# A change to a kernel

A Trainium2 kernel in raw Bass. Each change is traced through the code before it is run; then its result is given, and at the end why.

## The inputs

From the reference program:

~~~python
D_MODEL = 2048
BATCH = 1
SEQ = 256
DEPTH = 2
D_MIX = D_MODEL
EPS = 1e-6
SWA_HEAD_DIM = 64
SWA_HEADS = D_MIX // 2 // SWA_HEAD_DIM
SWA_KV_HEADS = 4
SWA_GROUP = SWA_HEADS // SWA_KV_HEADS
SWA_WIDTH = SWA_HEADS * SWA_HEAD_DIM
SWA_KV_WIDTH = SWA_KV_HEADS * SWA_HEAD_DIM
WINDOW = 128
ROT_DIM = SWA_HEAD_DIM // 4
ROPE_THETA = 500000.0
SG_WIDTH = D_MIX // 4
SG_GROUPS = 8
SG_GROUP_DIM = SG_WIDTH // SG_GROUPS
SG_CHUNK = 128
GLA_HEADS = 4
GLA_WIDTH = D_MIX // 4
GLA_DV = GLA_WIDTH // GLA_HEADS
GLA_DK = GLA_DV // 2
GLA_KEY_WIDTH = GLA_HEADS * GLA_DK
GLA_GATE_RANK = 16
GLA_GATE_TAU = 16.0
GLA_CHUNK = 64
IN_SIZES = (SWA_WIDTH, SWA_KV_WIDTH, SWA_KV_WIDTH,
            SG_WIDTH, SG_WIDTH,
            GLA_KEY_WIDTH, GLA_KEY_WIDTH, GLA_WIDTH,
            GLA_GATE_RANK,
            D_MIX)
IN_PROJ_WIDTH = SWA_WIDTH + 2 * SWA_KV_WIDTH + 2 * SG_WIDTH + 2 * GLA_KEY_WIDTH + GLA_WIDTH + GLA_GATE_RANK + D_MIX
CHUNK = 64
Q_BLOCK = 128
HA = 8
HB = 4
def setup_inputs(seed=0):
    out = dict(first_inputs(seed))
    for name, value in second_inputs(seed + 1).items():
        if name != "x":
            out[name + "_2"] = value
    return out
def setup_inputs(seed=0):
    import zlib
    import numpy as np
    out = dict(_drawn_inputs(seed))
    spreads = {}
    factors = {'swa_sinks': 7.861,
     'sg_ln_g': 6.328,
     'sg_ln_b': 8.0,
     'gla_b_gate': 3.141,
     'gla_norm_g': 2.973,
     'attn_norm_2': 3.655,
     'q_a_norm_2': 8.0,
     'kv_a_norm_2': 8.0,
     'lambda_q1_2': 7.929,
     'lambda_q2_2': 3.064,
     'lambda_k2_2': 3.648,
     'diff_subln_2': 5.616,
     'rel_bias_2': 7.268,
     'final_norm_2': 2.797}
    for name, (base, spread) in spreads.items():
        noise = np.random.default_rng([zlib.crc32(name.encode()), seed]).standard_normal(out[name].shape)
        drawn = base * np.exp(spread * noise) if base else spread * noise
        out[name] = __import__('jax').numpy.asarray(drawn.astype(out[name].dtype))
    for name, factor in factors.items():
        out[name] = (out[name] * factor).astype(out[name].dtype)
    return out
~~~

## The kernel

This version passes the check below. Parts that the changes do not touch are left out, as marked.

~~~python
from contextlib import ExitStack
import itertools
import math
import numpy as np
import concourse.bass as bass
from concourse import mybir
F32 = mybir.dt.float32
F32R = mybir.dt.float32r
I32 = mybir.dt.int32
ACT = mybir.ActivationFunctionType
ALU = mybir.AluOpType
AX = mybir.AxisListType
P = 128
TOK = 2
# ... lines 15 to 28 left out
COLS = 512
LINE = 512
HD = 64
QH, KVH = 16, 4
# ... lines 33 to 35 left out
GH, GDK, GDV, RANK = 4, 64, 128, 16
LEVELS = 7
# ... lines 38 to 49 left out
for _name, _n in (("ident", 128), ("inv_freq", HALF), ("ones", 128), ("swa", 256), ("chunk", 256), ("tril", 128),
# ... lines 51 to 53 left out
CONST_W = _at
CONST_FIRST = CONST_COLS["ones"][0]
def constants():
    q = np.arange(P)[:, None]
    k = np.arange(2 * P)[None, :]
    c = np.zeros((P, CONST_W), np.float32)
    def put(name, v):
        a, n = CONST_COLS[name]
        c[:, a:a + n] = v
    put("ident", np.eye(P))
    put("ones", 1.0)
    dist = q + P - k
    put("swa", np.where((dist >= 0) & (dist < P), 0.0, -BIG))
    put("chunk", np.where(k // 64 <= (q + P) // 64, 0.0, -BIG))
    put("tril", (q <= np.arange(P)[None, :]))
    f1 = np.float32(500000.0) ** (-(np.arange(HALF, dtype=np.float32) * np.float32(2.0 / 16)))
    put("inv_freq", f1[None, :])
    f2 = np.float32(10000.0) ** (-np.arange(32, dtype=np.float32) / np.float32(32))
    ang = np.arange(2 * P, dtype=np.float32)[:, None] * f2[None, :]
    lay = lambda v: v.reshape(2, P, 32).transpose(1, 0, 2).reshape(P, 64)
    put("cos2", lay(np.cos(ang.astype(np.float64))))
# ... lines 75 to 81 stand in the diff
        lv.append((s // b == late // b) & (s % b < b // 2))
    levels = np.concatenate([m.astype(np.int32) for m in lv], axis=1)
    slopes = (2.0 ** (-8.0 * (np.arange(4, dtype=np.float32) + 1.0) / 4)).astype(np.float32)
    d2 = np.abs(q + P - k).astype(np.float32)
    ok = k // 64 <= (q + P) // 64
    diff = np.concatenate([np.where(ok, -sl * d2, -BIG).astype(np.float32) for sl in slopes], axis=1)
    return c, levels, diff
def band():
    q, k = np.arange(P)[:, None], np.arange(2 * P)[None, :]
    return np.clip(q - k + 191, 0, REL - 1)
class Tally:
    def __init__(self):
        self.n = {}
    def __call__(self, sem, by=1):
        self.n[sem.name] = self.n.get(sem.name, 0) + by
        return self.n[sem.name]
    def so_far(self, sem):
        return self.n.get(sem.name, 0)
QUARTERS = 4
QC = KC // QUARTERS
def weight_products():
# ... lines 103 to 112 left out
    for l in range(DEPTH):
# ... lines 114 to 120 left out
        for name, k0, cnt in (("oa", 0, 8), ("ob", 8, 4), ("oc", 12, 4)):
# ... lines 122 to 146 left out
        self.groups = [(k, min(per, chunks - k)) for k in range(0, chunks, per)]
    def steps(self):
        tiles, groups = range(self.tiles), range(len(self.groups))
# ... lines 150 to 170 left out
def build(nc, io):
    ctx = ExitStack()
    with ctx:
# ... lines 174 to 192 left out
        K = {n: cst[:, a:a + w] for n, (a, w) in CONST_COLS.items()}
        ident = K["ident"]
# ... lines 195 to 208 left out
        x = sb("x", [P, TOK, D])
        hT_at = cursor[0]
        hT_both = sb("hT_both", [P, KC, 2, 2 * P], F32R)
        hT_hi, hT_lo = hT_both[:, :, 0], hT_both[:, :, 1]
        raw = sb("raw", [P, RAW_SLOTS, GROUP])
        ring_end = cursor[0]
        w_lo = at("w_lo", [P, RAW_SLOTS, GROUP], F32R, ring_end - 4 * RAW_SLOTS * GROUP)
        def blocks(slot, cnt, width):
            return slot[:, 0:cnt * width].rearrange("p (c n) -> p c n", n=width)
        w_hi = sb("w_hi", [P, SPLIT_SLOTS, GROUP], F32R)
        def hi_blocks(slot, cnt, width):
            pitch = (width + 3) // 4 * 4
            return blocks(w_hi[:, slot], cnt, pitch)[:, :, 0:width]
        hf = sb("hf", [P, 2, 2, 2 * P])
        work_at = cursor[0]
        A1 = Area(work_at)
        proj = A1("proj", [P, TOK, W1])
        sinks = A1("sinks", [P, DEPTH, QH])
        gnorm = A1("gnorm", [P, DEPTH, GDV])
        gup = A1("gup", [RANK, DEPTH, GH * GDK])
# ... lines 229 to 235 stand in the diff
        keys2 = [v[:].rearrange("p k n -> p (k n)") for v in (glx, glb)]
        rotation_tmp = [v[:, i, 0:(QH + KVH) * HALF] for v in (glx, glb) for i in range(2)]
        A1g = Area(A1.end)
        probs = A1("probs", [P, 2, COLS + 8])
        probsT = A1("probsT", [P, 2, COLS])
        gle = A1g("gle", [P, 2, 2, 2 * P])
        glf = A1g("glf", [P, 2, 2, 2 * P])
        A1k = Area(A1.end)
        q1T = A1("q1T", [P, QH // 2, 2 * P])
        k1T = A1("k1T", [P, KVH, 2 * P])
        probs_last = A1("probs_last", [P, COLS + 8])
        sgln = hf[:].rearrange("p a c n -> p a (c n)")
        ones_row = q1T[0:1, 0, 0:P]
        gq = A1k("gq", [P, 2, 2, 2 * P])
        gk = A1k("gk", [P, 2, 2 * P])
        qlev = [proj[:, i, C_SV:C_CQ].rearrange("p (v k n) -> p v k n", v=2, k=2) for i in range(2)]
        klev = [proj[:, i, C_K:C_SU].rearrange("p (k n) -> p k n", k=2) for i in range(2)]
        pairs = A1k("pairs", [P, 3, COLS])
        cgT = pairs[0:RANK, 2, 0:2 * P]
        probs_more = proj[:, 1, C_Z + 2 * COLS:C_Z + 3 * COLS + 8]
        raw_more = A1("raw_more", [P, MORE_SLOTS, GROUP])
        w_lo_more = at("w_lo_more", [P, MORE_SLOTS, GROUP], F32R, A1.end - 4 * MORE_SLOTS * GROUP)
# ... lines 258 to 262 left out
        oc = gle[:, :, :, :].rearrange("p a b n -> p (a b n)")
# ... lines 264 to 318 left out
        for area, end in ((A1, nc.sbuf_usable_end), (A2, nc.sbuf_usable_end), (A2m, nc.sbuf_usable_end),
                          (A1k, A1.end), (A2v, kv_at + 4 * 2 * HA * VA)):
            assert area.end <= end, (area.start, area.end, end)
        ps = ctx.enter_context(nc.psum_tensor("ps", [P, 8, COLS], F32))
# ... lines 323 to 325 left out
        class S:
# ... lines 327 to 342 left out
            act_bank_filled = sem("act_bank_filled")
            act_bank_drained = sem("act_bank_drained")
            dve_bank_filled = sem("dve_bank_filled")
# ... lines 346 to 352 left out
            var_ready = sem("var_ready")
            rstd_ready = sem("rstd_ready")
            rotated = sem("rotated")
            neg_max_ready = sem("neg_max_ready")
# ... lines 357 to 363 left out
            gla_padded = sem("gla_padded")
# ... lines 365 to 419 left out
        def plan(*parts, mods=()):
# ... lines 421 to 431 left out
            for step, (_, _, times) in enumerate(steps):
                L = state["L"] + step
                for _ in range(times):
                    if mods:
                        mods_at.setdefault(L, []).append(mod_group(*mods.pop(0)))
                while loaded <= min(step + AHEAD, len(steps) - 1):
                    job, q, _ = steps[loaded]
# ... lines 439 to 455 left out
        def product(name, lhs, **how):
            _, _, _, chunks, col0, ncols, width = shapes[name]
# ... lines 458 to 467 left out
        for l in range(DEPTH):
            parts += [(job, ()) for job in (
# ... lines 470 to 472 left out
                *[product(f"{name}{l}", hT, lhs0=k0, evac="dve") for name, k0 in (("oa", 0), ("ob", 8), ("oc", 12))],
# ... lines 474 to 479 left out
        slots, uses, before = [], [], []
# ... lines 481 to 484 left out
        for G in range(len(loads)):
            count = [count for first, count in changes if first <= G or first == changes[0][0]][-1]
            s = slots[-1] + 1 if G and slots[-1] + 1 < count else 0
            before.append(last_use.get(s))
            uses.append(uses[last_use[s]] + 1 if s in last_use else 1)
            slots.append(s)
            last_use[s] = G
        def raw_at(G):
            s = slots[G]
            return raw[:, s] if s < RAW_SLOTS else raw_more[:, s - RAW_SLOTS]
        def raw_pair_at(G):
            s = slots[G]
            v = raw[:, s:s + 2] if s < RAW_SLOTS else raw_more[:, s - RAW_SLOTS:s - RAW_SLOTS + 2]
            return v.rearrange("p s n -> p (s n)")
        def lo_at(G):
            s = slots[G]
            return w_lo[:, s] if s < RAW_SLOTS else w_lo_more[:, s - RAW_SLOTS]
        def landed(eng, G):
            eng.wait_ge(raw_landed[slots[G]], 16 * uses[G])
        def each_group(jobs_):
# ... lines 505 to 510 stand in the diff
                at.setdefault(L, []).append((jobs[name], first + b))
        def after(name, *steps):
            return [jobs[name].L + k for k in steps]
        for name in ("ina0", "in1", "c20"):
            lead(name, *after(name, 0), at=lead_first)
        lead("ina0", *after("ina0", 0), first=1)
        lead("in1", *after("in1", 0, 5, 8, 11, 14, 17, 20), first=1)
        lead("c20", *after("c20", 0, 1, 2, 3, 4, 5, 6), first=1)
        for q, name in enumerate(("inb0", "inc0", "ind0")):
            lead(name, *after(name, -2, -1), first=2 * q + 2)
        for l in range(DEPTH):
            lead(f"out{l}", *after(f"out{l}", -5, -4, -3, -2, -1, 0, 3, 4))
            lead(f"uqn{l}", *after(f"uqn{l}", -3, -2))
            lead(f"oa{l}", *after(f"oa{l}", -4, -3, -2, -1))
            lead(f"ob{l}", *after(f"ob{l}", -4, -3), first=4)
            lead(f"oc{l}", *after(f"oc{l}", -4, -3), first=6)
            lead(f"up{l}0", *after(f"up{l}0", -4, -3, -2, -1, 0, 1, 2, 3))
        lead("c21", *after("c21", -4, -3, -2, -1, 1, 2, 3, 4))
        led = {job.name for at in (lead_first, lead_at) for steps in at.values() for job, _ in steps}
        y_at = {L: (l, k) for l in range(DEPTH) for k, L in enumerate(after(f"out{l}", -9, -5, 1))}
# ... lines 531 to 555 left out
        def take(steps, k):
            for _ in range(k):
                next(steps)
        def finish(steps):
            for _ in steps:
# ... lines 561 to 586 left out
        class Mixer:
# ... lines 588 to 596 left out
            def e(self, g):
                t, hs = self.groups[g]
                width = (t + 1) * P + (1 if self is swa else 0)
# ... lines 600 to 606 left out
        def repeat(ap, times):
            return ap.unsqueeze(1).broadcast_to([ap.shape[0], times, ap.shape[-1]])
# ... lines 609 to 622 left out
        swa = Mixer(QH, HD, HD ** -0.5, (probs[:, 0], probs[:, 1], probs_more, probs_last), probsT, halved=True)
        swa.half_q = lambda h: q1T[:, h // 2]
        swa.half_k = lambda h: k1T[:, h // (QH // KVH)]
        swa.v = lambda h, kk: proj[:, kk, C_V + (h // 4) * HD:C_V + (h // 4 + 1) * HD]
        swa.prep = head_pairs(proj, C_Q, P, P, QH // 2, q1T)
        swa.prep += [([(0, P, flat(k1T[:, h:h + 2]))], [keys2[t][:, (h + a) * P:(h + a + 1) * P] for a in range(2) for t in range(TOK)])
                     for h in range(0, KVH, 2)]
        swa.masks = lambda t, hs: [(0, len(hs), repeat(K["swa"][:, (1 - t) * P:], len(hs)))]
        swa.out = lambda t, hs: proj[:, t, C_Q:C_Q + QH * HD].rearrange("p (h d) -> p h d", d=HD)[:, hs[0]:hs[-1] + 1:2]
# ... lines 632 to 641 left out
        mla.masks = lambda t, hs: [(0, len(hs), repeat(K["chunk"][:, (1 - t) * P:], len(hs)))]
# ... lines 643 to 660 left out
        def halves_of(v, lev):
            b = v.rearrange("p k (b n) -> p (k b) n", n=2 ** lev)
            return b[:, :, 0:2 ** lev // 2], b[:, :, 2 ** lev // 2:]
        def early(v, lev, all_of_it=False):
            if lev > LEVELS:
                return v[:, :, 0:P]
            return v if all_of_it else halves_of(v, lev)[0]
        GLA_SLOTS = 3 + LEVELS + 1 + 3
# ... lines 669 to 692 left out
        def x_complete(eng, l, half):
            if half == 1:
                eng.wait_ge(S.dve_evacuated, jobs[f"oc{l}"].E + 4)
            elif l:
# ... lines 697 to 700 left out
        def _(sp):
# ... lines 702 to 717 left out
        def _(pool):
# ... lines 719 to 724 left out
            pool.memset(minus_half[:], -0.5).then_inc(S.pool_step, 1)
            pool.wait_ge(S.pool_step, 1)
            pool.dma_start(stat[:, 32:34].bitcast(I32), io["positions"]).then_inc(S.positions_landed, 16)
            rsqrt(2)
            pool.wait_ge(S.group_multiplied, jobs["ind0"].L)
            for dst, src in ((cst[:, CONST_FIRST:], io["const"][:, CONST_FIRST:]), (cols2[:], io["cols2"]),
                             (sinks[:], io["swa_sinks"].partition_broadcast(P)),
                             (gnorm[:], io["gla_norm_g"].partition_broadcast(P)),
                             (gup[:], io["gla_w_gate_up"].rearrange("l r n -> r l n")),
                             (levels[:], io["levels"])):
                pool.dma_start(dst, src).then_inc(S.small_landed, 16)
            for l in range(DEPTH):
                if l:
                    rsqrt(1, 1)
                    pool.wait_ge(S.rstd_ready, n.so_far(S.var_ready))
                    pool.wait_ge(S.x_ready, 4 * l)
                pool.wait_ge(S.lhs_ready, KC // 2 * (2 * l + 1))
                pool.dma_start(sgln[:, 0], io["sg_ln_g"][l].partition_broadcast(P)).then_inc(S.norm_rows_landed, 16)
                pool.dma_start(sgln[:, 1], io["sg_ln_b"][l].partition_broadcast(P)).then_inc(S.norm_rows_landed, 16)
                if l == 0:
# ... lines 745 to 750 stand in the diff
                rsqrt(1, 0)
                if l == 0:
                    rsqrt(1, 1)
                    rsqrt(1, 0)
                else:
                    rsqrt(1, 1)
            for l in range(DEPTH):
                x_complete(pool, l, 0)
                pool.dma_start(lam4[:], io["lambdas"][l].partition_broadcast(P)).then_inc(S.rows_landed, 16)
                pool.dma_start(bias_d[:], io["diff_bias"].rearrange("p (h k) -> p h k", h=4)).then_inc(S.rows_landed, 16)
                rsqrt(2)
                rsqrt(4, 4)
                pool.wait_ge(S.mla_done, l + 1)
                pool.dma_start(bias_c[:], io["rel"][l]).then_inc(S.rows_landed, 16)
                pool.dma_start(subln[:], io["diff_subln_2"][l].partition_broadcast(P)).then_inc(S.rows_landed, 16)
                rsqrt(8)
                rsqrt(2)
            pool.wait_ge(S.group_multiplied, jobs["down11"].L + 2 * len(jobs["down11"].groups))
            pool.dma_start(frow[:], io["final_norm_2"].partition_broadcast(P)).then_inc(S.rows_landed, 16)
            rsqrt(1, 0)
            rsqrt(1, 1)
        @block.scalar
        def _(act):
            n = Tally()
            def link(ins):
                ins.then_inc(S.act_step, 1)
                act.wait_ge(S.act_step, n(S.act_step))
# ... lines 778 to 794 left out
            def evacuate(job, i):
# ... lines 796 to 820 left out
                for t in range(TOK):
# ... lines 822 to 826 left out
                    elif kind == "uqr":
                        dst = qr[:, t]
                    elif kind == "uv":
# ... lines 830 to 837 left out
            def split_bank(dst, b, scale=None, bias=None, layer=None):
                act.wait_ge(S.act_bank_filled, n(S.act_bank_filled))
# ... lines 840 to 844 left out
                src = ps[:, 6 + (n.so_far(S.act_bank_filled) - 1) % 2]
                if scale is None:
                    act.activation(hf[:, u % 2].rearrange("p c n -> p (c n)"), src, ACT.Copy).then_inc(S.act_bank_drained, 1)
                    act.wait_ge(S.act_bank_drained, n.so_far(S.act_bank_filled))
                else:
                    for c in range(2):
# ... lines 851 to 854 left out
                        a.then_inc(S.act_bank_drained if c else S.act_step, 1)
                    act.wait_ge(S.act_step, n(S.act_step))
                    act.wait_ge(S.act_bank_drained, n.so_far(S.act_bank_filled))
# ... lines 858 to 899 left out
            def x_squares(t):
                for half in range(2):
                    act.wait_ge(S.x_ready, 2 * t + half + 1)
                    act.activation(q1T[:, 0:4].rearrange("p h n -> p (h n)"), x[:, t, half * GROUP:(half + 1) * GROUP],
                                   ACT.Square, accum_out=stat[:, 16 + 4 * t + half:17 + 4 * t + half]
# ... lines 905 to 912 left out
            def split(job, b):
# ... lines 914 to 916 left out
                elif job.kind == "c2":
# ... lines 918 to 920 left out
                elif job.kind == "uqn":
                    split_bank(cT_hi, b, cols2[:, l, 32:36])
                elif job.kind == "up":
# ... lines 924 to 928 left out
            def wide():
                prev = None
                for job, i, j, L, splits in ahead(order):
# ... lines 932 to 938 left out
                    elif job.tail > 1 and i == job.tiles - 1 and j >= len(job.groups) - TOK:
# ... lines 940 to 973 left out
            def bank_copy(dst, width=COLS, scale=1.0):
                parts_copy([(0, dst.shape[0], dst)], width, scale)
            def parts_copy(parts, width=COLS, scale=1.0):
                act.wait_ge(S.act_bank_filled, n(S.act_bank_filled))
                b = 6 + (n.so_far(S.act_bank_filled) - 1) % 2
# ... lines 979 to 983 left out
                a.then_inc(S.act_bank_drained, 1)
            def attention(m, l):
# ... lines 986 to 989 left out
                if m.halved:
                    for s in range(0, len(m.groups) + 2, 2):
                        for g in m.joined(s - 2):
                            bank_copy(m.turned(g))
# ... lines 994 to 998 left out
                for s in range(len(m.groups) + m.lags[l]):
                    g = s - m.lags[l] + 1
                    if 0 <= g < len(m.groups):
                        bank_copy(m.probsT[:, g % 2])
# ... lines 1003 to 1005 left out
            def exponentials(m, g):
                hs, r = m.groups[g][1], g % 4
                act.wait_ge(S.neg_max_ready, n(S.neg_max_ready))
                for j in range(len(hs)):
                    e = m.e(g)[:, j]
                    a = act.activation(e, e, ACT.Exp, bias=smax[:, r, j:j + 1], accum_out=ssum[:, r, j:j + 1])
                    if j < len(hs) - 1:
                        link(a)
                a.then_inc(S.probs_ready, 1)
            f = lambda ap: ap.rearrange("p k n -> p (k n)")
            def gla(l):
                bank_copy(cgT, 2 * P)
                parts_copy([(0, GDK, gq[0:GDK, 0]), (GDK, P, gq[GDK:P, 1])], scale=GDK ** -0.5)
                yield
                bank_copy(gk[:].rearrange("p k n -> p (k n)"))
                act.wait_ge(S.gla_logits, l + 1)
                link(act.activation(f(gle[:, 0]), f(gle[:, 0]), ACT.Exp, scale=-1.0))
                act.activation(f(gle[:, 0]), f(gle[:, 0]), ACT.Ln, bias=K["ones"][:, 0:1]).then_inc(S.gla_ln, 1)
                yield
                yield
                for lev in range(1, LEVELS + 2):
                    act.wait_ge(S.gla_dist, n(S.gla_dist))
                    if lev >= 3:
# ... lines 1029 to 1036 stand in the diff
                    yield
                local = attention(swa, l)
                next(local)
                yield
                next(local)
                if l == 0:
                    d = jobs["ind0"]
                    act.wait_ge(S.dve_evacuated, d.E + 6)
                    u = proj[:, :, C_SU:C_CQ]
                    act.activation(u, u, ACT.Gelu_apprx_tanh).then_inc(S.gelu_ready, 1)
                yield
                next(local)
                if l == 0:
                    act.wait_ge(S.group_multiplied, d.L + d.tiles * len(d.groups))
                    for t in range(TOK):
                        a = act.activation(proj[:, t, d.turns * d.width:C_Z], ps[:, bank(d, d.turns, t), 0:d.width], ACT.Copy)
                    a.then_inc(S.pinned_copied, 1)
                yield
                yield from local
                for _ in range(spatial_slots(l)):
                    yield
# ... lines 1058 to 1101 left out
            for l in range(DEPTH):
                c2, oc_, up = (jobs[name] for name in (f"c2{l}", f"oc{l}", f"up{l}0"))
# ... lines 1104 to 1113 left out
                act.wait_ge(S.act_step, n.so_far(S.act_step))
# ... lines 1115 to 1132 left out
        def _(dve):
            n = Tally()
            def link(ins):
                ins.then_inc(S.dve_step, 1)
                dve.wait_ge(S.dve_step, n(S.dve_step))
# ... lines 1138 to 1169 left out
            def take_parts(job, p, k):
# ... lines 1171 to 1178 left out
                if k == 1:
# ... lines 1180 to 1183 left out
                    dve.wait_ge(S.dve_step, n.so_far(S.dve_step))
# ... lines 1185 to 1201 left out
            def tail(job, t):
# ... lines 1203 to 1207 left out
                if job.kind == "out":
# ... lines 1209 to 1223 left out
                    else:
                        for half in range(2):
                            update(t, slice(half * GROUP, (half + 1) * GROUP))
# ... lines 1227 to 1239 left out
            def closing(job):
# ... lines 1241 to 1256 left out
                for half in range(2):
                    update(1, slice(half * GROUP, (half + 1) * GROUP)).then_inc(S.x_ready, 1)
# ... lines 1259 to 1334 left out
            def dve_bank():
                u = n(S.dve_bank_filled)
                dve.wait_ge(S.dve_bank_filled, u)
                return 4 + (u - 1) % 2
            def drained(ins):
                ins.then_inc(S.dve_bank_drained, 1)
                dve.wait_ge(S.dve_bank_drained, n(S.dve_bank_drained))
# ... lines 1342 to 1374 left out
            def wide():
                prev = None
                ended = []
                for job, i, j, L, splits in ahead(order):
# ... lines 1379 to 1402 left out
                    if prev and (j == (0 if prev[0].kind in ("ob", "oc") else min(2 if job.kind == "out" else 1, last)) or job.swept):
# ... lines 1404 to 1429 left out
            def split_bank(job, b):
                dst_hi, dst_lo = job.lhs
                dve.wait_ge(S.lhs_hi, n(S.lhs_hi))
                u_ = n.so_far(S.lhs_hi) - 1
# ... lines 1434 to 1449 left out
            def rstd():
                dve.wait_ge(S.rstd_ready, n.so_far(S.var_ready))
            def rotate(heads_at, cos, sin, half, tmp, out_at=None):
                t1, t2 = heads_at(0, half), heads_at(half, 2 * half)
# ... lines 1454 to 1459 left out
                dve.tensor_tensor(out_at(0, half), a, b, ALU.subtract)
                return dve.tensor_tensor(out_at(half, 2 * half), c, d, ALU.add)
            def attention(m, l, meanwhile=()):
# ... lines 1463 to 1469 left out
                if m.halved:
                    for s_ in range(0, len(m.groups) + 2, 2):
# ... lines 1472 to 1479 left out
                        elif s_:
# ... lines 1481 to 1491 left out
            def softmax(m, l, g):
# ... lines 1493 to 1495 left out
                b = dve_bank()
                s = ps[:, b].rearrange("p (h k) -> p h k", h=nh)
                e = m.e(g)
                if m is swa:
                    dve.tensor_copy(e[:, :, nk:nk + 1], sinks[:, l, hs[0]:hs[-1] + 1:2].unsqueeze(2))
                for j0, j1, mask in m.masks(t, hs):
                    a = dve.scalar_tensor_tensor(out=e[:, j0:j1, 0:nk], in0=s[:, j0:j1], scalar=m.scale, in1=mask,
# ... lines 1503 to 1505 left out
                drained(a)
                a = dve.tensor_reduce(smax[:, r, 0:nh], e, AX.X, ALU.max, negate=True)
                a.then_inc(S.neg_max_ready, 1)
            def out(m, g):
                t, hs = m.groups[g]
                nh, r = len(hs), g % 4
                b = dve_bank()
# ... lines 1513 to 1515 left out
                drained(dve.tensor_tensor(m.out(t, hs), o, spread(rec, m.dv), ALU.mult))
            def join(g):
# ... lines 1518 to 1520 left out
                dve.wait_ge(S.probs_ready, n.so_far(S.probs_ready))
# ... lines 1522 to 1528 left out
            def difference_out(g):
# ... lines 1530 to 1532 left out
                drained(dve.tensor_copy(o, ps[:, dve_bank(), 0:nh * P].rearrange("p (h d) -> p h d", h=nh)))
            def rotation1(l):
# ... lines 1535 to 1540 left out
                for t in range(TOK):
                    qk = proj[:, t, 0:heads * HD].rearrange("p (h d) -> p h d", d=HD)
                    cos, sin = repeat(cs1[:, 0, t], heads), repeat(cs1[:, 1, t], heads)
# ... lines 1544 to 1575 left out
            def spatial_mask(l):
                dve.wait_ge(S.rows_landed, rows_value(1, l))
                dve.tensor_tensor(sgwT[:], sgwT[:], repeat(K["tril"], SGG), ALU.mult).then_inc(S.spatial_masked, 1)
            def spatial(l):
# ... lines 1580 to 1590 left out
                for half in range(2):
                    b = dve_bank()
                    for j in range(4):
                        g = 4 * half + j
# ... lines 1595 to 1599 left out
                    drained(a)
                yield
            def dist(lev):
                e = gle[:, lev % 2]
                if lev <= LEVELS:
                    n_b = 2 ** lev
                    (g0, g1), (e0, e1) = halves_of(glb[:], lev), halves_of(e, lev)
                    mid = g0[:, :, n_b // 2 - 1:n_b // 2].broadcast_to([P, 4 * P // n_b, n_b // 2])
                    dve.tensor_tensor(e0, g0, mid, ALU.subtract)
                    dve.tensor_tensor(e1, mid, g1, ALU.subtract).then_inc(S.gla_dist, 1)
                else:
                    dve.tensor_tensor(e[:, :, 0:P], glb[:, :, 0:P],
                                      glb[:, :, P - 1:P].broadcast_to([P, 2, P]), ALU.subtract)
                    dve.tensor_scalar(e[:, :, P:2 * P], glb[:, :, P:2 * P], -1.0, None, ALU.mult).then_inc(S.gla_dist, 1)
            def scaled(lev):
                q, e, o = gq[:], glf[:, lev % 2], qlev[lev % 2]
                if lev <= LEVELS:
                    half = 2 ** lev // 2
                    q = q.rearrange("p v k (b n) -> p v (k b) n", n=2 * half)[:, :, :, half:]
                    o = o.rearrange("p v k (b n) -> p v (k b) n", n=half)
                    e = halves_of(e, lev)[1]
                else:
                    q, e = q[:, :, :, P:2 * P], e[:, :, P:2 * P]
                e = e.unsqueeze(1).broadcast_to([P, 2, e.shape[1], e.shape[2]])
                dve.tensor_tensor(o, q, e, ALU.mult)
# ... lines 1625 to 1646 stand in the diff
                link(dve.tensor_scalar(glx[:, 0], ps[:, b, 0:2 * P], cols1[:, l, 72:73], None, ALU.add))
# ... lines 1648 to 1656 stand in the diff
                for kt in range(2):
                    for t in range(TOK):
                        s = slice(t * P, (t + 1) * P)
                        link(dve.tensor_tensor_scan(glb[:, kt, s], K["ones"], glx[:, kt, s], 0.0, ALU.mult, ALU.add))
                dist(1)
                dist(2)
                consume(0)
                yield
                for lev in range(1, LEVELS + 2):
                    dve.wait_ge(S.gla_factor, n(S.gla_factor))
                    scaled(lev)
                    if lev + 2 <= LEVELS + 1:
                        dist(lev + 2)
# ... lines 1670 to 1680 stand in the diff
                yield
                rstd()
                for t in range(TOK):
                    y = proj[:, t, C_CV:C_CV + COLS].rearrange("p (h d) -> p h d", h=GH)
                    link(dve.tensor_tensor(y, oc[:, t * COLS:(t + 1) * COLS].rearrange("p (h d) -> p h d", h=GH),
                                           spread(stat[:, 8 + 4 * t:12 + 4 * t], GDV), ALU.mult))
                    link(dve.tensor_tensor(y, y, repeat(gnorm[:, l], GH), ALU.mult))
                yield
            def mixers1(l):
                if l:
                    yield from rotation1(l)
                    yield
                else:
                    dve.wait_ge(S.small_landed, 16 * 6)
                    yield
                yield from attention(swa, l, () if l else spatial_norm(l))
                yield from spatial(l)
                yield from gla(l)
            def mla_steps(l):
                dve.wait_ge(S.rows_landed, rows_value(2, l, "first"))
                link(dve.tensor_tensor(lamt[:], lam4[:, 0:2], lam4[:, 2:4], ALU.mult))
# ... lines 1702 to 1704 left out
                for t in range(TOK):
                    q = qr[:, t].rearrange("p (h d) -> p h d", h=HA)
                    cos, sin = K["cos2"][:, 32 * t:32 * t + 32], K["sin2"][:, 32 * t:32 * t + 32]
                    link(rotate(lambda a, b: q[:, :, a:b], repeat(cos, HA), repeat(sin, HA), 32,
# ... lines 1709 to 1712 left out
                    a = dve.tensor_copy(k_rope[:, t], repeat(kr, 2))
# ... lines 1714 to 1719 left out
            def dif_steps(l, lam_init):
# ... lines 1721 to 1731 left out
                for t in range(TOK):
                    link(dve.tensor_tensor(yd[t], yd[t], spread(stat[:, 8 + 4 * t:12 + 4 * t], P), ALU.mult))
                    dve.scalar_tensor_tensor(out=yd[t], in0=yd[t], scalar=1.0 - lam_init, in1=repeat(subln[:], 4),
                                             op0=ALU.mult, op1=ALU.mult).then_inc(S.yd_ready, 1)
                yield
            def chk_steps(l):
                dve.wait_ge(S.rows_landed, rows_value(2, l))
                link(dve.tensor_tensor(bias_c[:], bias_c[:], repeat(K["chunk"], 4), ALU.add))
# ... lines 1740 to 1743 left out
            link(dve.tensor_copy(stat[:, 34:36], stat[:, 32:34].bitcast(I32)))
# ... lines 1745 to 1822 left out
        def _(pe):
            n = Tally()
            def act_bank():
                u = n(S.act_bank_filled) - 1
                if u >= 2:
                    pe.wait_ge(S.act_bank_drained, u - 1)
                return 6 + u % 2
            def dve_bank():
                u = n(S.dve_bank_filled) - 1
                if u >= 2:
                    pe.wait_ge(S.dve_bank_drained, u - 1)
                return 4 + u % 2
            def dve_done():
                pe.wait_ge(S.dve_bank_drained, n.so_far(S.dve_bank_filled))
            def transposes(sources, rows=P):
                b = act_bank()
                for j, s in enumerate(sources):
                    mm = pe.transpose(ps[0:rows, b, j * P:(j + 1) * P], s, ident)
                mm.then_inc(S.act_bank_filled, 1)
            def multiply(job, i, j, L, led_to):
# ... lines 1843 to 1845 left out
                elif j == 0 and T >= 2 and not pinned(job, i):
# ... lines 1847 to 1871 left out
                mm = group_product(job, i, j, L, (0,), led_to)
                if j == len(job.groups) - 1:
                    mm.then_inc(S.first_token, 1)
                    for back in reversed(range(job.tail)):
                        group_product(job, i, j - back, L - back, (1,)).then_inc(S.group_multiplied, 1)
            def group_product(job, i, j, L, tokens, led_to=None):
# ... lines 1878 to 1897 left out
                for c, t, o in terms:
                    mm = pe.matmul(o, rows(lo, c, t), wh[:, c], start=False, stop=stop and c == cnt - 1)
                return mm
            def seven_products(job, p, j, L):
                h, q = int(job.name[-1]), quad_at[L]
                first, last = j == min(job.quads[p]), j == max(job.quads[p])
                if first:
                    dve_done()
                    pe.wait_ge(S.act_bank_drained, n.so_far(S.act_bank_filled))
# ... lines 1907 to 1927 left out
                for o, a, w, _, own in plain:
                    pe.matmul(o, a[0], w, start=own and first, stop=False)
                pe.wait_ge(S.group_read, group_at[L] + 1)
                for o, a, _, w, own in plain:
                    pe.matmul(o, a[0], w, start=False, stop=False)
                for o, a, w, _, own in plain:
                    mm = pe.matmul(o, a[1], w, start=False, stop=own and last)
                mm.then_inc(S.group_multiplied, 2)
                pe.wait_ge(S.combos_rounded, q + 1)
                for o, a, w, _, own in mixed:
                    pe.matmul(o, a[0], w, start=own and first, stop=False)
                pe.wait_ge(S.combos_split, q + 1)
                for o, a, _, w, own in mixed:
                    pe.matmul(o, a[0], w, start=False, stop=False)
                for o, a, w, _, own in mixed:
                    mm = pe.matmul(o, a[1], w, start=False, stop=own and last)
                mm.then_inc(S.combos_multiplied, 1)
# ... lines 1945 to 1954 left out
            def low_turned(job, i, j, L):
# ... lines 1956 to 1958 left out
                for c in range(cnt):
                    for f in range(2):
                        mm = pe.matmul(ps[:, bank(job, i, f), 0:2 * P], wl[:, c, f * P:(f + 1) * P], hT_hi[:, k0 + c],
                                       start=False, stop=k0 + c == job.chunks - 1)
                return mm
            def heads_product(job, i, j, L, led_to):
# ... lines 1965 to 1982 left out
                for c, h, o in terms:
                    mm = pe.matmul(o, wh[:, c, h * P:(h + 1) * P], cT_lo[:, at0 + c], start=False,
                                   stop=stop and c == cnt - 1 and h % 2 == 1)
                return mm
            def lead_chunk(job, c, t):
# ... lines 1988 to 1998 left out
                if job.kind == "oc":
                    return proj2[:, t, C_QC + (c - 12) * P:C_QC + (c - 11) * P]
                return xn[:, t, n_]
            def busy(times):
                for _ in range(times):
                    pe.matmul(ps[:, 4, 0:P], ident, ident, start=True, stop=True)
            def busy_until(job):
# ... lines 2006 to 2008 left out
                elif job.name == "in1":
# ... lines 2010 to 2012 left out
                elif job.name == "c20":
                    dve_done()
                    busy(10)
            def turn(job, b):
# ... lines 2017 to 2019 left out
                elif kind in ("ina", "in"):
                    pe.wait_ge(S.xn_ready, 4 * l + b // 2 + 1)
                elif kind == "c2" and l == 0:
                    pe.wait_ge(S.x_ready, 4 * (DEPTH - 1) + b // 2 + 1)
                elif kind in ("c2", "up"):
                    if kind == "c2":
                        pe.wait_ge(S.parts_drained, superpairs["down01", 1] + 1)
                    last = jobs[f"down{l - 1}1" if kind == "c2" else f"oc{l}"]
                    pe.wait_ge(S.dve_evacuated, last.E + b // 2 + 1)
                elif kind == "uqn":
                    pe.wait_ge(S.c_scaled, 4 * (l + 1))
                elif kind == "oa":
                    pe.wait_ge(S.mla_done, l + 1)
                elif kind == "ob":
                    pe.wait_ge(S.yd_ready, TOK * (l + 1))
                elif kind == "oc":
                    dve_done()
                transposes([lead_chunk(job, c, t) for c in (2 * b, 2 * b + 1) for t in range(TOK)])
            def fills():
                for job, i, j, L in each_group(order):
# ... lines 2040 to 2046 left out
                    elif L == 0:
# ... lines 2048 to 2065 left out
            def attention(m, l):
                for i, (_, sources) in enumerate(m.prep):
# ... lines 2068 to 2070 left out
                    prepared = n.so_far(S.act_bank_filled)
                    if i % 2 or i == len(m.prep) - 1:
                        yield
                if m.halved:
                    for s in range(0, len(m.groups) + 2, 2):
                        if s == 0:
                            pe.wait_ge(S.act_bank_drained, prepared)
# ... lines 2078 to 2087 left out
                        copied = n.so_far(S.act_bank_filled)
                        yield
                        for g in m.joined(s - 2):
                            pe.wait_ge(S.act_bank_drained, copied if m is dif else copied - 1 + g % 2)
# ... lines 2092 to 2094 left out
                for s in range(len(m.groups) + m.lags[l]):
                    if s < len(m.groups):
                        t, hs = m.groups[s]
                        nk = (t + 1) * P
                        if s == 0:
                            pe.wait_ge(S.act_bank_drained, prepared)
                        b = dve_bank()
                        o = ps[:, b, 0:len(hs) * nk].rearrange("p (h k) -> p h k", k=nk)
                        for j, w, q, k, first, last in m.scores(t, hs):
                            mm = pe.matmul(o[:, j:j + w], q, k, start=first, stop=last)
                        mm.then_inc(S.dve_bank_filled, 1)
                    copied = n.so_far(S.act_bank_filled)
# ... lines 2107 to 2111 left out
                    if g >= 0:
                        pe.wait_ge(S.act_bank_drained, copied)
                        times_values(m, g)
                    yield
            def half_scores(m, g):
                t, hs = m.groups[g]
                nk = (t + 1) * P
                banks = [dve_bank(), dve_bank()]
                for a, j, q, k in half_heads(m, t, hs):
                    mm = pe.matmul(ps[:, banks[a], j * nk:(j + 1) * nk], q, k, start=j == 0 or m is not mla, stop=m is not mla)
                    if j == len(hs) - 1 and m is not mla:
                        mm.then_inc(S.dve_bank_filled, 1)
                for a in range(2) if m is mla else ():
                    for j, h in enumerate(m.groups[g + a][1]):
                        q, k = mla.full(t, h)
                        mm = pe.matmul(ps[:, banks[a], j * nk:(j + 1) * nk], q, k, start=False, stop=j == len(hs) - 1)
                    mm.then_inc(S.dve_bank_filled, 1)
# ... lines 2129 to 2131 left out
            def times_values(m, g):
                t, hs = m.groups[g]
                b = dve_bank()
                for j, h in enumerate(hs):
                    for kk in range(t + 1):
                        i = j * (t + 1) + kk
                        mm = pe.matmul(ps[:, b, j * m.dv:(j + 1) * m.dv], m.turned(g)[:, i * P:(i + 1) * P],
                                       m.v(h, kk), start=kk == 0, stop=kk == t)
                mm.then_inc(S.dve_bank_filled, 1)
            def spatial(l):
                for _ in range(spatial_slots(l) - 1):
# ... lines 2143 to 2146 left out
                for half in range(2):
                    b = dve_bank()
                    for j in range(4):
                        g = 4 * half + j
                        mm = pe.matmul(ps[:, b, j * P:(j + 1) * P].rearrange("p (n c) -> p n c", n=TOK), sgwT[:, g],
                                       proj[:, :, C_SV + g * SGD:C_SV + (g + 1) * SGD], start=True, stop=True)
                    mm.then_inc(S.dve_bank_filled, 1)
                yield
            def gla(l):
# ... lines 2156 to 2161 left out
                prepared = n.so_far(S.act_bank_filled)
                yield
                pe.wait_ge(S.act_bank_drained, prepared)
                transposes([proj[:, t, C_CK + kt * P:C_CK + (kt + 1) * P] for kt in range(2) for t in range(TOK)])
                prepared = n.so_far(S.act_bank_filled)
                b = dve_bank()
                for kt in range(2):
                    mm = pe.matmul(ps[:, b, kt * 2 * P:(kt + 1) * 2 * P], gup[:, l, kt * P:(kt + 1) * P], cgT,
                                   start=True, stop=True)
                mm.then_inc(S.dve_bank_filled, 1)
                yield
                def level(lev):
                    if lev == 0:
                        for t in range(TOK):
                            b = dve_bank()
                            n_ = slice(t * P, (t + 1) * P)
                            for kt in range(2):
                                mm = pe.matmul(ps[:, b, kt * 2 * P:(kt + 1) * 2 * P].rearrange("p (v n) -> p v n", v=2),
                                               gk[:, kt, n_], gq[:, :, kt, n_], start=True, stop=True)
                            mm.then_inc(S.dve_bank_filled, 1)
# ... lines 2182 to 2188 stand in the diff
                            at = (t * 2 + kt) * 2 * width
# ... lines 2190 to 2198 stand in the diff
                for lev in range(1, LEVELS + 2):
# ... lines 2200 to 2214 stand in the diff
                yield
                if l:
                    yield
                if l == 0:
                    pe.wait_ge(S.small_landed, 16 * 6)
                pe.wait_ge(S.rotated, n(S.rotated))
                yield from attention(swa, l)
                yield from spatial(l)
                yield from gla(l)
            def mla_steps(l):
                yield
                yield
                pe.wait_ge(S.act_evacuated, jobs[f"uv{l}"].E + 2)
                yield from attention(mla, l)
            def dif_steps(l):
                pe.wait_ge(S.act_evacuated, jobs[f"rest2{l}"].E + 2)
                yield from attention(dif, l)
                yield
                yield
            def chk_steps(l):
                pe.wait_ge(S.act_evacuated, jobs[f"rest2{l}"].E + 5)
# ... lines 2236 to 2239 left out
            for k in range(4):
                mm = pe.matmul(ps[:, k], ones_row, c_row[0:1, k // 2, k % 2 * COLS:(k % 2 + 1) * COLS], start=True, stop=True)
            mm.then_inc(S.c_spread, 1)
# ... lines 2243 to 2255 left out
def kernel(**inputs):
# ... lines 2257 to 2260 left out
    const, levels, diff = constants()
# ... lines 2262 to 2275 left out
    arrays["const"], arrays["levels"], arrays["diff_bias"] = const, levels, diff
# ... lines 2277 to 2285 left out
~~~

## The check

Each version is built for the chip and then run in the instruction-level simulator with its race detector on. The run must end, and the outputs must be finite and agree with the reference within bounds. A version can fail by a data race, a semaphore race, a deadlock, NaN or inf, wrong values, a read of memory that it has not written, or a refusal by the build. The simulator fills memory that was never written with NaN and refuses most reads of bytes that still belong to an earlier tile.

## Change 1, to the kernel above

~~~diff
--- before.py
+++ after.py
@@ -75,7 +75,7 @@
     put("sin2", lay(np.sin(ang.astype(np.float64))))
     s = np.arange(P)[:, None]
     t = np.arange(P)[None, :]
-    lv = [s == t]
+    lv = []
     for n in range(1, LEVELS + 1):
         b = 2 ** n
         late = np.nonzero(np.arange(P) % b >= b // 2)[0][None, :]
@@ -229,7 +229,7 @@
         hcol = A1("hcol", [P, KC])
         gcol = A1("gcol", [P, KC])
         c_row = A1("c_row", [P, 2, GROUP])
-        levels = A1("levels", [P, P + LEVELS * P // 2], I32)
+        levels = A1("levels", [P, LEVELS * P // 2], I32)
         sgwT = at("sgwT", [P, SGG, P], F32, A1.end)
         glx = A1("glx", [P, 2, 2 * P])
         glb = A1("glb", [P, 2, 2 * P])
@@ -505,6 +505,7 @@
             for job in jobs_:
                 for q, (i, j) in enumerate(job.steps()):
                     yield job, i, j, job.L + q
+        oc_copied = {}
         lead_first, lead_at = {}, {}
         def lead(name, *steps, first=0, at=lead_at):
             for b, L in enumerate(steps):
@@ -745,6 +746,9 @@
                     rsqrt(2)
                 pool.wait_ge(S.neg_max_ready, len(swa.groups) * l + 1)
                 pool.dma_start(sgwT[:], io["sg_wT"][l]).then_inc(S.rows_landed, 16)
+                pool.wait_ge(S.neg_max_ready, len(swa.groups) * (l + 1))
+                pool.memset(gq[GDK:P, 0], 0.0).then_inc(S.gla_padded, 1)
+                pool.memset(gq[0:GDK, 1], 0.0).then_inc(S.gla_padded, 1)
                 if l:
                     rsqrt(2)
                 rsqrt(8)
@@ -1029,8 +1033,13 @@
                         act.wait_ge(S.gla_scaled, l * (LEVELS + 1) + lev - 2)
                     act.activation(f(glf[:, lev % 2]), f(gle[:, lev % 2]), ACT.Exp, scale=-1.0 / 16).then_inc(S.gla_factor, 1)
                     yield
-                for _ in range(3):
-                    yield
+                bank_copy(pairs[:, 2])
+                yield
+                for t in range(TOK):
+                    bank_copy(oc[:, t * COLS:(t + 1) * COLS])
+                oc_copied[l] = n.so_far(S.act_bank_filled)
+                yield
+                yield
             def mixers1(l):
                 yield
                 if l:
@@ -1625,22 +1634,18 @@
                 k, e, g = (early(v, lev, lev <= 2) for v in (klev[lev % 2], glf[:, lev % 2], gk[:]))
                 dve.tensor_tensor(k, e, g, ALU.mult).then_inc(S.gla_scaled, 1)
             def consume(lev):
-                if lev > LEVELS:
-                    b = dve_bank()
-                    drained(dve.tensor_copy(pairs[:, 2], ps[:, b]))
-                elif lev:
+                if lev:
                     half = 2 ** lev // 2
                     b = dve_bank()
                     late = pairs[:, 0:2].rearrange("p t (h b n) -> p (t h) b n", h=GH, n=2 * half)[:, :, :, half:]
-                    mask = levels[:, P + (lev - 1) * P // 2:P + lev * P // 2].rearrange("p (b n) -> p b n", n=half)
+                    mask = levels[:, (lev - 1) * P // 2:lev * P // 2].rearrange("p (b n) -> p b n", n=half)
                     drained(dve.copy_predicated(late, mask.unsqueeze(1).broadcast_to([P, 2 * GH, P // 2 // half, half]),
                                                 ps[:, b].rearrange("p (g b n) -> p g b n", g=2 * GH, n=half)))
                 else:
                     for t in range(TOK):
                         b = dve_bank()
-                        drained(dve.copy_predicated(pairs[:, t].rearrange("p (h n) -> p h n", h=GH),
-                                                    repeat(levels[:, 0:P], GH),
-                                                    ps[:, b].rearrange("p (h n) -> p h n", h=GH)))
+                        drained(dve.tensor_tensor(pairs[:, t].rearrange("p (h n) -> p h n", h=GH),
+                                                  ps[:, b].rearrange("p (h n) -> p h n", h=GH), repeat(ident, GH), ALU.mult))
             def gla(l):
                 yield
                 b = dve_bank()
@@ -1648,9 +1653,6 @@
                 drained(dve.tensor_scalar(glx[:, 1], ps[:, b, 2 * P:4 * P], cols1[:, l, 73:74], None, ALU.add))
                 dve.scalar_tensor_tensor(out=gle[:, 0], in0=glx[:], scalar=-1.0, in1=glx[:], op0=ALU.mult, op1=ALU.max
                                          ).then_inc(S.gla_logits, 1)
-                dve.memset(gq[GDK:P, 0], 0.0)
-                dve.memset(gq[0:GDK, 1], 0.0).then_inc(S.gla_padded, 1)
-                link(dve.memset(pairs[:, 0:2], 0.0))
                 yield
                 dve.wait_ge(S.gla_ln, l + 1)
                 link(dve.scalar_tensor_tensor(out=glx[:], in0=glx[:], scalar=0.0, in1=gle[:, 0], op0=ALU.min, op1=ALU.subtract))
@@ -1670,11 +1672,8 @@
                     if lev >= 2:
                         consume(lev - 1)
                     yield
-                consume(LEVELS + 1)
-                yield
-                for t in range(TOK):
-                    b = dve_bank()
-                    drained(dve.tensor_copy(oc[:, t * COLS:(t + 1) * COLS], ps[:, b]))
+                yield
+                dve.wait_ge(S.act_bank_drained, oc_copied[l])
                 link(dve.tensor_tensor(osq, oc, oc, ALU.mult))
                 link(dve.tensor_reduce(stat[:, 0:8], osq.rearrange("p (h d) -> p h d", h=8), AX.X, ALU.add))
                 variance([(0, 8, GDV)])
@@ -2182,7 +2181,7 @@
                         return
                     pe.wait_ge(S.gla_scaled, n(S.gla_scaled))
                     q, k = qlev[lev % 2], klev[lev % 2]
-                    b = dve_bank()
+                    b, filled = (act_bank(), S.act_bank_filled) if lev > LEVELS else (dve_bank(), S.dve_bank_filled)
                     tiles, width = (TOK, P // 2) if lev <= LEVELS else (1, P)
                     for t in range(tiles):
                         for kt in range(2):
@@ -2190,9 +2189,9 @@
                             mm = pe.matmul(ps[:, b, at:at + 2 * width].rearrange("p (v n) -> p v n", v=2),
                                            k[:, kt, t * P:(t + 1) * P], q[:, :, kt, t * width:(t + 1) * width],
                                            start=True, stop=True)
-                    mm.then_inc(S.dve_bank_filled, 1)
+                    mm.then_inc(filled, 1)
                 pe.wait_ge(S.act_bank_drained, prepared)
-                pe.wait_ge(S.gla_padded, l + 1)
+                pe.wait_ge(S.gla_padded, 2 * (l + 1))
                 level(0)
                 yield
                 yield
@@ -2200,15 +2199,16 @@
                     level(lev)
                     yield
                 dve_done()
+                pe.wait_ge(S.act_bank_drained, n.so_far(S.act_bank_filled))
                 for t in range(TOK):
-                    b = dve_bank()
+                    b = act_bank()
                     terms = [(0, 0)] if t == 0 else [(1, 1), (2, 0)]
                     for h in range(GH):
                         for a, (i, sv) in enumerate(terms):
                             mm = pe.matmul(ps[:, b, h * P:(h + 1) * P], pairs[:, i, h * P:(h + 1) * P],
                                            proj[:, sv, C_CV + h * P:C_CV + (h + 1) * P],
                                            start=a == 0, stop=a == len(terms) - 1)
-                    mm.then_inc(S.dve_bank_filled, 1)
+                    mm.then_inc(S.act_bank_filled, 1)
                 yield
                 yield
             def mixers1(l):
~~~

### Trace

1. The hunks, in order.
- a. `lv = []`: the diagonal mask leaves `levels`.
- b. `levels` shrinks from 128+448 = 576 to 448 int32 columns, and later A1 buffers move down 512 bytes.
- c. New dict `oc_copied`.
- d. Pool waits `neg_max_ready` ≥ len(swa.groups)·(l+1), then does two memsets of `gq` halves, each incrementing `gla_padded`.
- e. ACT `gla` gains `bank_copy(pairs[:, 2])` and two `bank_copy(oc[...])` (banks 6/7, `act_bank_filled`/`act_bank_drained`). It stores `oc_copied[l]` and keeps three yields.
- f. DVE `consume`: the top-level branch is removed, the mask offset loses P, and level 0 becomes `tensor_tensor(ps × ident)`.
- g. DVE loses the two `gq` memsets and the `pairs` memset.
- h. DVE loses `consume(LEVELS + 1)` and the `oc` copies, and waits `act_bank_drained` ≥ `oc_copied[l]`.
- i. PE level 8 goes to an act bank.
- j. PE waits `gla_padded` ≥ 2(l+1).
- k. PE waits for all act banks drained, and the final products go to act banks.

2. Masks (a, b, f). Seven masks of 64 columns give 448, which matches the tile. Level 1 reads 0:64, level 4 reads 192:256, level 7 reads 384:448, all in range. `sgwT` sits at `A1.end` and moves with `glx`. Space only shrinks.

3. Level 0 without the `pairs` memset. The multiply writes all 512 columns of `pairs[:, t]`: the score on the diagonal, score × 0 off it. The scores must be finite. `gq` is filled by ACT's `parts_copy` in two halves and by Pool zeros in the other two, so every byte is written. One input is PSUM and one is SBUF, which is legal on DVE. `drained` follows each write, so the later `copy_predicated` is ordered behind it.

4. What do the Pool memsets overwrite? `A1k = Area(A1.end)` is taken just before `q1T`, so `gq` ([P,2,2,256] fp32 = 4096 B per partition) covers `q1T[:, 0:4]` (4×256×4 = 4096 B). `gq[GDK:P, 0]` is partitions 64–127 of `q1T[:, 0:2]`, and `gq[0:GDK, 1]` is partitions 0–63 of `q1T[:, 2:4]`. A memset of SBUF on Pool is legal, with start partitions 0 and 64.

5. The last readers of `q1T` before the memsets: PE's swa score matmuls. DVE `softmax` waits `dve_bank_filled` (attached to a score matmul), drains, and its reduce increments `neg_max_ready`. At count len(groups)·(l+1), the last group's bank has been waited on. The Trainium skill, "TensorE: Matmul & The Clock Gate", states that matmuls complete in program order. In `half_scores` the last matmul carries an increment, and the bank waited on last is the one filled last, so all score reads of `q1T` precede the memsets. Do the counts hold at l=1? The passing line waits len·l+1 on the same semaphore, which fits a count that only swa increments across both layers of this stage. ACT's prep writes to `q1T` come before the scores through `pe.wait_ge(S.act_bank_drained, prepared)`. ACT's `x_squares` scratch in `q1T[:, 0:4]` comes earlier in ACT's order than layer 1's prep copies.

6. Accesses after the memsets. ACT writes `gq[0:GDK, 0]` and `gq[GDK:P, 1]`, which are disjoint partitions, as are the two memsets from each other. PE level 0 waits `gla_padded` ≥ 2, then ≥ 4. Both memsets of a layer are needed to reach the count, since layer 1's increments depend on layer 1's swa, which PE runs after passing the wait for 2. DVE `scaled` reads slices of `gq[:]`, including zeros that DVE itself used to write. Is that read ordered behind Pool? `consume(0)` precedes the loop and waits `dve_bank_filled` from level-0 matmuls issued after the `gla_padded` wait. That chain closes it.

7. Can the new Pool wait deadlock? At l=1 it stands before `if l: rsqrt(2)`. At l=0 an `rsqrt(2)` comes earlier, matching `spatial_norm(l)` passed as `meanwhile`. At l=1 `attention(swa, l, ())` has nothing in the meantime, so the later `rsqrt(2)` is not tied to swa by any printed line. The earlier `rsqrt(1, 1)` stands before the new wait. The `sgwT` DMA is issued before the new wait too. The body of `spatial` (1580–1590), the body of `rsqrt` and the interleaving are left out. On the printed lines nothing in swa needs later Pool work.

8. Bank counts. PE act-bank fills in `gla` grow by three (level 8, t=0, t=1), and ACT adds three `bank_copy` calls in the same order. DVE-bank fills drop by three on PE, and DVE drops three `dve_bank()` calls. DVE still runs `consume(1..7)` for lev = 2..8. Level 8 has tiles=1, width=128, at = 0 and 256, covering 512 columns, which matches the default `COLS` width. Yields: ACT 3→3, DVE has one bare yield before and after, PE is unchanged. If wide work is interleaved at yields, the act-bank order needs the same slot on both engines. PE fills level 8 in the slot ending its loop. ACT's Exp for lev 8 sits in the slot before its copy, and ACT runs one slot ahead of PE: ACT has 2 + 2 yields before its loop, PE has 1 + 1 + 2 = 4 as printed, with lines 2156–2161 left out and DVE showing a leading yield. Counting DVE gives 1 + 1 + 1 = 3 printed yields before its loop, with one more possible in context. DVE's old `consume(8)` came after its loop, as ACT's copy does now. The driver is left out, so alignment cannot be settled further than equal yield counts.

9. `pairs[:, 2]` written by ACT. It aliases `cgT`, which ACT wrote and PE's gate matmul read. The level-8 fill comes after that matmul on PE, so the write follows the read. PE reads `pairs[:, 2]` after the new `act_bank_drained` wait, and `pairs[:, 0:2]` after `dve_done()`.

10. `oc` written by ACT. `oc` is all of `gle`. Earlier users are DVE `dist(7)` and `dist(8)` (writes) and ACT's Exp reads for lev 7 and 8. The Exp waited on `gla_dist`. Its increment `gla_factor` → DVE `scaled(8)` → `gla_scaled` → PE level 8 → final matmuls → `act_bank_filled` → ACT copy. So the same-engine write-after-read is closed by a semaphore chain. DVE reads `oc` after `act_bank_drained` ≥ `oc_copied[l]`, the count including both copies. `@block.scalar` is defined before the DVE block, so the dict entry exists if blocks are traced in definition order. A default scale of 1.0 leaves the values unchanged.

11. DVE later overwrites `proj[..., C_CV]`, which PE's final matmuls read. The old order came through `dve_bank_filled`. The new one runs matmul → `act_bank_filled` → copy → `act_bank_drained` → DVE wait, and holds. The t=1 accumulation has `start` on a=0 per head, with each group finished before the next begins. Bank reuse is guarded by `act_bank()` waiting u−1 drains.

12. Weighing. No certain fault appears on the printed lines. The riskiest new access is Pool's memset over `q1T` bytes, closed by `pool.wait_ge(S.neg_max_ready, len(swa.groups) * (l + 1))` before it and `pe.wait_ge(S.gla_padded, 2 * (l + 1))` after it. Remaining uncertainty lies in the unseen interleaving of act banks and in Pool's position at l=1. The forecast is a pass.

Verdict before the run: it passes the check (chance of passing: 77 in 100).

### Result

The version failed with a data race.

~~~text
RaceCondition: Serialization hazard (Pool instruction with Q7 core 0 writing SBUF partitions 64-79 then Pool instruction with Q7 core 4 writing SBUF partitions 64-79): the earlier instruction is Pool instruction #30 and engine Pool is only synchronized with Pool instructions through #26 when the current instruction issues; two Q7 cores both reading, or both writing, the same 16 SBUF partitions at the same time can corrupt data and hang the Pool engine (seen on trn2 hardware). Make the Pool engine wait for the earlier instruction's completion before it issues the current one.
Earlier instruction:
I-2566 :  PL Memset wait:S[neg_max_ready]>=24 out=[dt.float32@gq_87_set+65536:[[1024, 64], [1, 512]]] mode=Const constant=0  update:S[gla_padded]++1
Current instruction:
I-2569 :  PL TensorTensor wait:S[var_ready]>=8 out=[dt.float32@stat_55_set+8:[[64, 128], [1, 2]]] in=[dt.float32@stat_55_set:[[64, 128], [1, 2]], dt.float32@minus_half_54_set:[[8, 128], [1, 2]]] op=AluOpType.pow  update:S[rstd_ready]++1
~~~

## Trying a fix

The message concerns Pool alone. I-2566 is the new memset of `gq[GDK:P, 0]`: it starts at partition 64, so Q7 core 0 writes partitions 64-79. I-2569 is a `pow` over 128 partitions, where core 4 writes 64-79. With 4 + 8 = 12 swa groups, `neg_max_ready` 24 means layer 1. `var_ready` 8 therefore likely belongs to the `rsqrt(2)` under `if l:`, directly behind the memsets. Its variance does not depend on `gla_padded`, and Pool never waits for its own memsets. The added memsets set this off; the second has the same start-dependent mapping. Pool must see both completions before its next compute instruction. One wait on `gla_padded` for 2(l+1), right behind the pair, supplies that in both layers. The memsets share no partitions, so none is needed between them.

~~~diff
--- before.py
+++ after.py
@@ -750,4 +750,5 @@
                 pool.memset(gq[GDK:P, 0], 0.0).then_inc(S.gla_padded, 1)
                 pool.memset(gq[0:GDK, 1], 0.0).then_inc(S.gla_padded, 1)
+                pool.wait_ge(S.gla_padded, 2 * (l + 1))
                 if l:
                     rsqrt(2)
~~~

Two increments per layer make 2, then 4, so the wait is met only when all memsets issued so far have completed; each `rsqrt` behind it starts ordered. The wait needs only Pool's own preceding work, so it adds no cycle, and it changes no count or space. The run had reached layer 1, so layer 0's bank order has likely been exercised. What remains is a fault later in layer 1 that this stop hid, a small risk. Chance of passing: 89 in 100.

The patched version passed the check.

The run confirms that ordering Pool behind the memsets clears the hazard; it was not run on a chip. The cause's "Pool must see both completions" is too strong: the second memset starts at partition 0, so its cores match the `pow`'s. Waiting for 2(l+1) covers both and is sound. "4 + 8" rests on left-out `Mixer` lines. "Pool never waits for its own memsets" holds only for a direct wait: in layer 0 the next `pow`, that of `rsqrt(8)`, follows a variance that DVE computes from PE's final products, which come after the `gla_padded` wait. The body of `rsqrt` and the code that makes layer 1's `rsqrt(2)` variance are left out, so which call I-2569 belongs to is inferred; the message itself shows that nothing ordered it behind I-2566. The patch cures the fault.

## Why change 1 failed

Two Q7 cores must not both write, or both read, the same 16 partitions unsynchronised, even at different bytes: the message's rule. The Trainium skill, "GPSIMD Engine Reference", agrees that consecutive Pool instructions are no barrier between cores. On trn2 such meetings have been seen to corrupt data and hang the engine; whether these meet depends on timing, and this version was not run on a chip. Before the change, the memsets ran on DVE.

The trace in hindsight. No step checked the memsets against the next Pool compute instruction. Step 4 closed on "A memset of SBUF on Pool is legal, with start partitions 0 and 64". Steps 5 and 6 followed only accesses to the `q1T`/`gq` bytes, assuming that disjoint bytes need no order.

Step 7 reached the spot, noting that "the later `rsqrt(2)` is not tied to swa by any printed line", but asked only about deadlock. It did not ask whether that call waits for the memsets. The printed code showed no Pool wait on `gla_padded` before `if l: rsqrt(2)`, while the existing `pool.memset(minus_half[:], -0.5)` is followed by `pool.wait_ge(S.pool_step, 1)`.

Step 8 miscounts: ACT's `gla` has 1 + 2 = 3 yields before its loop, not "2 + 2". Three against PE's four printed yields is what gives the one-slot lead it claimed. Its "one more possible in context" for DVE is also wrong: every line of DVE's `gla` up to its loop is printed, and they hold three yields. Step 12 is false in holding that the memsets' risk was "closed by" the `neg_max_ready` and `gla_padded` waits and that no certain fault appears: in layer 1 neither wait orders Pool's next compute instruction behind the memsets. The trace named no second fault.

To carry over. When work moves onto Pool, check each new Pool compute instruction against the Pool compute instructions before and after it in every loop trip, even where their bytes are disjoint. If two of them both write, or both read, common partitions and their start partitions give those to different cores, look for a wait that shows the earlier one complete, direct or through a chain, or an explicit drain.
